# A change to a kernel

A Trainium2 kernel in raw Bass. Each change is traced through the code before it is run; then its result is given, and at the end why.

## The inputs

From the reference program:

~~~python
D_MODEL = 1024
BATCH = 1
SEQ = 512
DEPTH = 2
GRID_W = 64
ROPE_THETA = 10000.0
Q_BLOCK = 128
EPS = 1e-6
GQA_HEADS = 8
GQA_KV_HEADS = 2
GQA_GROUP = GQA_HEADS // GQA_KV_HEADS
GQA_HEAD_DIM = D_MODEL // 16
GQA_Q_W = GQA_HEADS * GQA_HEAD_DIM
GQA_KV_W = GQA_KV_HEADS * GQA_HEAD_DIM
MLA_HEADS = 8
MLA_NOPE_DIM = D_MODEL // 16
MLA_ROPE_DIM = D_MODEL // 32
MLA_V_DIM = D_MODEL // 16
MLA_QK_DIM = MLA_NOPE_DIM + MLA_ROPE_DIM
MLA_Q_RANK = (3 * D_MODEL) // 8
MLA_KV_RANK = D_MODEL // 4
MLA_OUT_W = MLA_HEADS * MLA_V_DIM
D_FF = 4 * D_MODEL
SPLIT_SIZES = (GQA_Q_W, GQA_KV_W, GQA_KV_W, MLA_Q_RANK, MLA_KV_RANK, MLA_ROPE_DIM, 2 * D_MODEL)
IN_W = sum(SPLIT_SIZES)
SPLIT_POINTS = [int(v) for v in np.cumsum(SPLIT_SIZES)[:-1]]
N_A_LAYERS = DEPTH // 2
N_B_LAYERS = DEPTH - N_A_LAYERS
D_SSM = D_MODEL
SSM_GROUP = 16
N_GROUPS = D_SSM // SSM_GROUP
STATE = 64
N_HEADS = 16
HEAD_DIM = 64
D_ATT = N_HEADS * HEAD_DIM
D_FF_2 = 2816
CONV_W = 3
DT_MIN = 1e-3
def setup_inputs(seed=0):
    out = dict(first_inputs(seed))
    for name, value in second_inputs(seed + 1).items():
        if name != "x":
            out[name + "_2"] = value
    return out
def setup_inputs(seed=0):
    import zlib
    import numpy as np
    out = dict(_drawn_inputs(seed))
    spreads = {}
    factors = {'norm_mix_2': 8.0,
     'norm_ffn_2': 5.57,
     'norm_kv_2': 8.0,
     'norm_final_2': 8.431,
     'ssm_a_re_2': 64.0,
     'ssm_a_im_2': 29.68,
     'ssm_log_dt_2': 47.024,
     'ssm_b_re_2': 33.92,
     'ssm_b_im_2': 39.44,
     'ssm_c_re_2': 40.688,
     'ssm_c_im_2': 42.56,
     'ffn_conv_b_2': 8.0}
    for name, (base, spread) in spreads.items():
        noise = np.random.default_rng([zlib.crc32(name.encode()), seed]).standard_normal(out[name].shape)
        drawn = base * np.exp(spread * noise) if base else spread * noise
        out[name] = __import__('jax').numpy.asarray(drawn.astype(out[name].dtype))
    for name, factor in factors.items():
        out[name] = (out[name] * factor).astype(out[name].dtype)
    return out
~~~

## The kernel

This version passes the check below. Parts that the changes do not touch are left out, as marked.

~~~python
import math
from contextlib import ExitStack
import numpy as np
import concourse.bass as bass
from concourse import mybir
F32 = mybir.dt.float32
F32R = mybir.dt.float32r
ALU = mybir.AluOpType
ACT = mybir.ActivationFunctionType
AX_X = mybir.AxisListType.X
P = 128
SEQ = 512
DM = 1024
DT = DM // P
LAYERS = 2
EPS = 1e-6
# ... lines 17 to 22 left out
QT = HEADS * HD // P
# ... lines 24 to 26 left out
CQT, CKT = Q_RANK // P, KV_RANK // P
FF_TILES = 4096 // P
# ... lines 29 to 34 stand in the diff
HIDDEN = -2.0 ** 100
LOG_EXP = "natural_log_exp_and_others"
MAGIC = 1.5 * 2.0 ** 23
INV2PI = 1.0 / (2.0 * math.pi)
PI_A, PI_B = 6.28125, 0.0019350051879882812
PI_C = 2.0 * math.pi - PI_A - PI_B
CHUNKS_L = 124
CHUNKS = 2 * CHUNKS_L + 192
# ... lines 43 to 48 stand in the diff
    def after(self, l, k):
        return l * self.per_layer + (k + 1 + self.slots)
# ... lines 51 to 70 stand in the diff
    def add(self, kind, take="", **info):
        at = {}
        for item in take.split():
            name, n = (item.split(":") + ["1"])[:2]
            at[name] = self.total.get(name, 0)
            self.total[name] = at[name] + int(n)
        step = Step(kind, **at, **info)
        self.steps.append(step)
        return step
def linear(plan, jobs, after, lag=1):
    mm = []
    for x in range(len(jobs) + lag):
# ... lines 83 to 89 stand in the diff
    return mm.c + len(mm.kt) - 1
def attention_steps(plan):
    n = 2 * HEADS * KT
    mm = ev = None
    value_j = {}
    for x in range(n + 8):
# ... lines 96 to 115 left out
        if 0 <= m < HEADS and phase == 0:
            mm = plan.add("mla_mm", "c j:2", h=m, kt=[None])
        if 2 <= m <= HEADS + 1 and phase == 1:
            plan.add("mla_v", "b vh", h=m - 2, j=value_j[m - 2])
        if 0 <= m < HEADS and phase == 1:
            ev = plan.add("mla_evac", "rot mk", h=m, j=mm.j, done=mm.c)
            value_j[m] = mm.j
            rotation = dict(what="mla", h=m, rot=ev.rot, j=ev.j, rows=QK)
        if 0 <= m < HEADS and phase == 2:
            plan.add("turn_in", **rotation)
# ... lines 126 to 132 stand in the diff
    def first_products(x, mm):
        what, i = items[x]
        take = {"q": "s rot", "k": "s rot", "v": "", "cq": "s cn", "ckv": "s cn", "kr": "rot"}[what]
        group = {"q": 1 + i, "k": 1 + QT, "cq": 2 + QT, "ckv": 3 + QT}.get(what)
# ... lines 137 to 143 left out
    def rotate(kind, x):
        what, i = items[x]
        if what in ("q", "k", "kr"):
            take = "b" if kind == "turn" else "g qk" if kind == "turn_in" and what != "kr" else ""
            st = plan.add(kind, take, what=what, i=i, x=x, rot=ev[x].rot, s=ev[x].s, j=ev[x].j, h=0,
                          rows=QK if what == "kr" else P)
    def finish(x):
        what, i = items[x]
        rotate("turn_in", x)
        if what == "v":
            plan.add("gqa_v", "b vh", x=x, j=ev[x].j)
# ... lines 155 to 161 stand in the diff
    attention_steps(plan)
    plan.add("regain", "n:8", gain=0)
    def gates_and_branches(x, mm):
        what, m = ("ga", "gb", "br_a", "br_b")[x % 4], x // 4
        plan.add("evac_" + what, {"ga": "ge", "gb": "ge", "br_b": "mt"}.get(what, ""), m=m, j=mm.j,
                 done=mm.c)
        if what == "gb" and m:
            plan.add("merge", "mg", m=m - 1)
    jobs = []
    for m in range(DT):
        jobs += [dict(kt=[DT], cols=P, rhs="u"), dict(kt=[DT], cols=P, rhs="u"),
                 dict(kt=[QT], cols=P, rhs="ya"), dict(kt=[QT], cols=P, rhs="yb")]
# ... lines 174 to 211 stand in the diff
        if 1 <= x <= PAIRS:
            plan.add("s5_rot", "ro", p=x - 1)
# ... lines 214 to 223 left out
    def glu(x, mm):
        if x % 2 == 0:
            plan.add("evac_glu_gate", "gg", m=x // 2, j=mm.j, done=mm.c)
        else:
# ... lines 228 to 241 stand in the diff
           dict(evac=lambda x, mm: plan.add("evac_q2", "q2", m=x, j=mm.j, done=mm.c)))
    for x in range(H2 + 4):
# ... lines 244 to 258 left out
            plan.add("sb_out", "o", h=x - 3)
# ... lines 260 to 271 stand in the diff
for st in SECOND.steps:
    if st.kind in ("norm", "regain"):
        st.last_use = last_use
    elif st.kind == "mm" and st.rhs in ("u", "s5"):
        last_use = done_of(st)
turns = {st.rot: st.b for st in LAYER.steps if st.kind == "turn"}
for st in LAYER.steps:
    if st.kind == "turn_in" and st.rot:
        st.turn_before = turns[st.rot - 1]
# ... lines 281 to 287 left out
COL = [0, SEQ, 2 * SEQ, SEQ + 3 * P]
WIDE = [SEQ - P * k for k in range(KT)]
G_BIAS = 32
G_Q, G_K, G_CQ, G_CKV = 48, 49, 50, 53
N_LAYER_PARAMS = 55
S_GAIN = {("mix", 0): 0, ("mix", 1): 8, ("ffn", 0): 16, ("ffn", 1): 24, ("kv", 0): 32, ("final", 0): 40}
S_D, S_CONV, S_A = 48, 56, 56 + 2 * C_TILES * 4
N_SECOND_PARAMS = S_A + 3 * PAIRS
MATS = ("ident", "ones", "ones_head", "rot_a", "rot_b", "neg_tri", "neg_ones", "mask")
def build(nc, weights, x, layer_params, second_params, mats, tables, steps_t, s5_b, s5_c, out):
    ctx = ExitStack()
    with ctx:
# ... lines 300 to 302 left out
        def at(name, kb, shape, dt=F32):
            return nc.alloc_sbuf_tensor_at(name, shape, dt, offset=start + int(kb * KB))
        X = at("X", 0, [P, DT, SEQ])
        RSTD = at("RSTD", 16, [P, SEQ])
# ... lines 307 to 309 left out
        UH = at("UH", 50, [P, DT, SEQ], F32R)
# ... lines 311 to 313 left out
        FF = at("FF", 82, [P, DT, SEQ])
        TMP = at("TMP", 98, [P, 4, SEQ])
        A0 = 106
# ... lines 317 to 332 left out
        RH = at("RH", A0 + 84, [P, SEQ], F32R)
# ... lines 334 to 339 stand in the diff
        HH = at("HH", A0, [P, HALF, SEQ], F32R)
# ... lines 341 to 345 left out
        BBT = at("BBT", A0 + 16, [P, 2, DT, P])
# ... lines 347 to 352 stand in the diff
        S5T = at("S5T", A0 + 44, [P, 26, SEQ])
# ... lines 354 to 368 left out
        MAT = at("MAT", 202, [P, 3, P])
        MATR = at("MATR", 203.5, [P, 4, P], F32R)
        LP = at("LP", 205.5, [P, N_LAYER_PARAMS])
        MASK = at("MASK", 207.1875, [P, P])
        STAT = at("STAT", 205.8125, [P, 3, 4])
        SP_ = at("SP_", 205.875, [P, N_SECOND_PARAMS])
        IDENT, ONES, ONES_HEAD = (MAT[:, k, :] for k in range(3))
# ... lines 376 to 378 left out
        def stat_bank(g):
            return BANK[6 if g % 2 == 0 else 3]
        def signal(name, kind, slots=0):
            return Signal(ctx.enter_context(nc.semaphore(name)), LAYER.total.get(kind, 0), slots)
# ... lines 383 to 387 left out
        x_in, par_in, mat_in, tab_in, s5_in, y_out = (ctx.enter_context(nc.semaphore(k)) for k in (
# ... lines 389 to 391 left out
        x_done = signal("x_done", "x", DT)
# ... lines 393 to 398 stand in the diff
        rh, rl, rcos, rdone = signal("rh", "rot"), signal("rl", "rot"), signal("rcos", "rot"), signal("rdone", "rot")
        rot_h, rot_l = signal("rot_h", "rot"), signal("rot_l", "rot")
# ... lines 401 to 407 left out
        pv, y_h, y_l = signal("pv", "pv"), signal("y_h", "pv"), signal("y_l", "pv")
        gate = signal("gate", "ge")
        merged, merged_h, merged_l = (signal(k, "mt") for k in ("merged", "merged_h", "merged_l"))
# ... lines 411 to 417 stand in the diff
        ge_q, ge_l, v2_l = (signal(k, "") for k in ("ge_q", "ge_l", "v2_l"))
        ge_a, ge_p, ge_h = (signal(k, "") for k in ("ge_a", "ge_p", "ge_h"))
# ... lines 420 to 426 left out
        def rotation_ready(l, st):
            if st.what in "qk":
                return turned_in.sem, turned_in.after(l, st.qk)
            return bank_free.sem, bank_free.after(l, st.j)
        def sine(st):
            return FF[:, st.rot % 2, :] if st.what == "mla" else KVF[:, st.rot % 2, :]
        def f32(ap):
            return ap.bitcast(F32)
        def slot_words(ap, slot, n):
            return ap[:, slot, 0:n]
        def s5a(k):
            return S5A[:, k, :]
# ... lines 439 to 457 left out
        def _(pool):
            def layer_inputs(l):
                pool.wait_ge(x_done.sem, x_done.room(l, DT - 1))
# ... lines 461 to 464 left out
                for k in range(2):
# ... lines 466 to 473 stand in the diff
                    cos = 0 if st.what in "qk" else 2
                    pool.tensor_tensor(FF[0:st.rows, 4 + st.rot % 2, :], FF[0:st.rows, 6 + st.rot % 2, :],
                                       FF[0:st.rows, cos, :], ALU.mult).then_inc(rcos.sem, 1)
                elif st.kind == "turn":
                    rows = slice(0, st.rows)
                    pool.wait_ge(rcos.sem, rcos.after(l, st.rot))
# ... lines 480 to 503 left out
            def second_block():
# ... lines 505 to 512 left out
                def ts(out_, a, s1, s2, op0, op1=None):
# ... lines 514 to 516 left out
                        chain(pool.tensor_scalar(out_, a, s1, s2, op0, op1))
# ... lines 518 to 528 stand in the diff
                    elif st.kind == "s5_params1":
                        ts(s5a(3), s5a(2), INV2PI, MAGIC, ALU.mult, ALU.add)
# ... lines 531 to 583 left out
                    elif st.kind == "evac_cup":
                        u = (FF[:, 7, :], TMP[:, 2, :])[st.m % 2]
                        pool.wait_ge(bank_free.sem, bank_free.after(2, st.j))
                        pool.wait_ge(cge.sem, cge.after(2, st.cu))
                        pool.tensor_tensor(u, u, FF[:, 5 + st.m % 2, :], ALU.mult).then_inc(ct.sem, 1)
                        pool.wait_ge(chh.sem, chh.after(2, st.cu))
                        pool.tensor_tensor(CHL[:, st.m, :], u, f32(CHH[:, st.m, :]), ALU.subtract).then_inc(chl.sem, 1)
            with pool.Fori(0, LAYERS) as l:
                layer_inputs(l)
                for st in LAYER.steps:
                    step(l, st)
# ... lines 595 to 613 left out
        def _(act):
# ... lines 615 to 624 left out
            def square(l, s, src):
                act.wait_ge(summed.sem, summed.room(l, s))
                act.activation(TMP[0:src.shape[0], s % 2, :], src, ACT.Square).then_inc(sq.sem, 1)
            def factor(l, g, last_s, dst, scale, bias):
                act.wait_ge(summed.sem, summed.after(l, last_s))
                act.activation(dst, stat_bank(g)[:], ACT.Ln, bias=bias, scale=scale).then_inc(logged.sem, 1)
                act.wait_ge(logged.sem, logged.after(l, g))
                act.activation(dst, dst, ACT.Exp, scale=-0.5).then_inc(rstd.sem, 1)
# ... lines 633 to 647 stand in the diff
                    cut_next(l, st, LAYER_WORDS)
# ... lines 649 to 657 stand in the diff
                    act.wait_ge(bank_free.sem, bank_free.after(l, st.j))
                    square(l, st.s, TMP[:, 2 + st.x % 2, :])
                elif kind in ("evac_cq", "evac_ckv"):
                    k, gain = small_input(st)
                    act.wait_ge(bank_free.sem, bank_free.after(l, st.j))
                    act.activation(CH[:, k, :], TMP[:, 2 + st.x % 2, :], ACT.Copy, scale=gain).then_inc(c_h.sem, 1)
# ... lines 664 to 709 left out
                elif kind in ("evac_ga", "evac_gb"):
# ... lines 711 to 713 left out
                    bias = G_BIAS + DT * b + st.m
                    act.activation(t, t, ACT.Sigmoid, bias=LP[:, bias:bias + 1]).then_inc(gate.sem, 1)
                elif kind == "merge":
                    act.wait_ge(merged.sem, merged.after(l, st.mg))
                    act.activation(MH[:, st.m, :], FF[:, 4 + st.m % 2, :], ACT.Copy).then_inc(merged_h.sem, 1)
                    if st.m == DT - 1:
# ... lines 720 to 728 stand in the diff
            def second(st):
                kind = st.kind
                copy = ACT.Copy
                if kind == "mm":
                    cut_next(2, st, SECOND_WORDS)
                elif kind in ("norm", "regain"):
                    g = S_GAIN[st.gain]
                    if st.last_use is not None:
# ... lines 737 to 745 stand in the diff
                    act.wait_ge(sp_pool.sem, 2)
                    act.activation(s5a(7), s5a(1), ACT.Exp).then_inc(sp_act.sem, 1)
                elif kind == "s5_params2":
                    act.wait_ge(sp_pool.sem, 12)
                    act.activation(s5a(8), s5a(2), ACT.Sin).then_inc(sp_act.sem, 1)
                    act.activation(s5a(9), s5a(2), ACT.Abs).then_inc(sp_act.sem, 1)
                    act.activation(S5AR[:], s5a(5), copy).then_inc(sp_act.sem, 1)
                    act.wait_ge(sp_act.sem, 5)
                    act.activation(s5a(10), s5a(9), ACT.Sin, bias=math.pi / 2, scale=-1.0).then_inc(sp_act.sem, 1)
                elif kind == "s5_params4":
                    for k in range(4):
                        act.wait_ge(sp_pe.sem, k + 1)
# ... lines 758 to 773 stand in the diff
                    act.activation(f[1], f[0], ACT.Square).then_inc(ge_a.sem, 1)
                    act.wait_ge(ge_p.sem, ge_p.after(2, 3 * st.m + 1))
                    act.activation(f[2], f[1], ACT.Sigmoid, scale=2.0 * math.sqrt(2.0 / math.pi)).then_inc(ge_a.sem, 1)
                elif kind == "s5_gelu1":
                    act.wait_ge(ge_p.sem, ge_p.after(2, 3 * st.m + 2))
                    act.activation(UH[:, st.m, :], FF[:, 4 * (st.m % 2) + 3, :], copy).then_inc(ge_h.sem, 1)
# ... lines 780 to 821 left out
                elif kind == "sb_weights_hi":
                    act.wait_ge(we.sem, we.after(2, st.h))
                    act.activation(WTH[st.h % 3][:], SBW[st.h % 3][:], copy).then_inc(w_h.sem, 1)
                elif kind == "sb_out_cut":
                    rows = slice(st.h % 2 * HD, st.h % 2 * HD + HD)
                    act.wait_ge(o.sem, o.after(2, st.h))
# ... lines 828 to 834 stand in the diff
            act.sem_inc(expd.sem, 2)
# ... lines 836 to 842 left out
        def _(dve):
# ... lines 844 to 865 left out
            def step(l, st):
# ... lines 867 to 875 left out
                elif kind in ("evac_cq", "evac_ckv"):
                    t = TMP[:, 2 + st.x % 2, :]
                    times_rstd(l, st, t)
                    k, gain = small_input(st)
# ... lines 880 to 968 left out
                        dve.tensor_copy(FF[:, st.m, :], b[:]).then_inc(bank_free.sem, 1)
# ... lines 970 to 976 stand in the diff
                                                 ALU.mult, ALU.add).then_inc(x_done.sem, 1)
                elif kind == "evac_up":
                    b = from_bank(l, st)
                    t = TMP[:, 2 + st.m % 2, :]
                    if st.up >= 2:
                        dve.wait_ge(hid_f.sem, hid_f.after(l, st.up - 2))
                        dve.wait_ge(hid_h.sem, hid_h.after(l, st.up - 2))
                    dve.scalar_tensor_tensor(t, b[:], 0.0, RSTD[:], ALU.max, ALU.mult).then_inc(bank_free.sem, 1)
            def second(st):
# ... lines 986 to 994 left out
                    times_rstd(2, st, S5U[:, st.m, :])
# ... lines 996 to 1025 stand in the diff
                    for k, (b, v) in enumerate(((re, c), (im, s), (im, c), (re, s))):
                        dve.tensor_tensor(a[k], b, v, ALU.mult).then_inc(ro.sem, 1)
# ... lines 1028 to 1146 left out
        def _(pe):
# ... lines 1148 to 1153 left out
            def linear_job(l, st, ready):
# ... lines 1155 to 1158 left out
                for i, kt in enumerate(st.kt):
                    c = st.c + i
                    pe.wait_ge(lo.sem, lo.after(l, c))
                    for k in range(kt):
                        if st.first:
                            pe.wait_ge(*ready(k0 + k))
                        cols = slice(k * st.cols, (k + 1) * st.cols)
# ... lines 1166 to 1176 left out
            def add_square(l, s, g, ones, first, last):
                if first and g >= 2:
# ... lines 1179 to 1184 stand in the diff
                if kind in ("norm", "regain"):
                    state["n"] = st.n
                elif kind == "mm":
                    n = state["n"]
                    ready = {"u": lambda k: (ul.sem, ul.after(l, n + k)),
# ... lines 1190 to 1192 left out
                             "hidden": lambda k: (hid_l.sem, hid_l.after(l, state["up"] - HALF + 1 + k))}[st.rhs]
                    linear_job(l, st, ready)
# ... lines 1195 to 1208 stand in the diff
                    pe.wait_ge(rl.sem, rl.after(l, st.rot))
                    pe.wait_ge(turn_free.sem, turn_free.room(l, st.b))
# ... lines 1211 to 1268 left out
            def second_pe(st):
# ... lines 1270 to 1272 left out
                elif kind == "mm":
                    n = state["n"]
                    ready = {"u": lambda k: (ul.sem, ul.after(2, n + k)),
                             "s5": lambda k: (ge_l.sem, ge_l.after(2, k)),
                             "conv": lambda k: (chl.sem, chl.after(2, state["cu"] - C_TILES + 1 + k)),
                             "y2": lambda k: (o_l.sem, o_l.after(2, 2 * k + 1))}[st.rhs]
                    linear_job(2, st, ready)
                    state["j"] = st.j
# ... lines 1281 to 1288 stand in the diff
                        for t in range(4):
# ... lines 1290 to 1373 left out
def packed(w, k0, kt, c0, cols, rows=None):
# ... lines 1375 to 1378 left out
    def whole(matrix, c0, n, cols=P):
# ... lines 1380 to 1402 left out
        for half in range(2):
# ... lines 1404 to 1408 left out
        up, down = w["ffn_w_up_2"][layer], w["ffn_w_down_2"][layer]
# ... lines 1410 to 1432 left out
    rows = []
    for l in range(LAYERS):
        cols = [by_tile(w[k][l]) for k in ("pre_mix_g", "post_mix_g", "pre_ffn_g", "post_ffn_g", "b_gate")]
        cols += [np.tile(w[k][l], 2)[:, None] for k in ("q_norm_g", "k_norm_g")]
        cols += [by_tile(w[k][l]) for k in ("q_a_norm_g", "kv_a_norm_g")]
        rows.append(np.concatenate(cols, axis=1))
# ... lines 1439 to 1441 left out
def second_parameters(w):
    cols = [by_tile(w["norm_mix_2"][0]), by_tile(w["norm_mix_2"][1]), by_tile(w["norm_ffn_2"][0]),
            by_tile(w["norm_ffn_2"][1]), by_tile(w["norm_kv_2"]), by_tile(w["norm_final_2"]),
            by_tile(w["ssm_d_2"][0].reshape(-1))]
    for layer in range(LAYERS):
        taps = [by_tile(w["ffn_conv_w_2"][layer, k, 0]) for k in range(3)] + [by_tile(w["ffn_conv_b_2"][layer])]
        cols.append(np.stack(taps, axis=2).reshape(P, C_TILES * 4))
    cols += [by_pair(w["ssm_a_re_2"][0]), by_pair(w["ssm_a_im_2"][0]),
             by_pair(np.repeat(w["ssm_log_dt_2"][0][:, None], STATE, axis=1))]
    return np.concatenate(cols, axis=1)
# ... lines 1452 to 1460 left out
        for half in (a, a + dim // 2):
# ... lines 1462 to 1465 left out
def angles(dim):
    token = np.arange(SEQ)
    row, col = (token // GRID_W).astype(np.float32), (token % GRID_W).astype(np.float32)
    half = dim // 2
# ... lines 1470 to 1473 left out
def constants():
# ... lines 1475 to 1479 left out
    tables = np.zeros((4, P, SEQ), np.float32)
# ... lines 1481 to 1487 stand in the diff
    from concourse.bass_utils import run_bass_kernel_spmd as _run
    w = {name: np.asarray(a) for name, a in inputs.items()}
    mats, tables, steps = constants()
# ... lines 1491 to 1508 left out
~~~

## The check

Each version is built for the chip and then run in the instruction-level simulator with its race detector on. The run must end, and the outputs must be finite and agree with the reference within bounds. A version can fail by a data race, a semaphore race, a deadlock, NaN or inf, wrong values, a read of memory that it has not written, or a refusal by the build. The simulator fills memory that was never written with NaN and refuses most reads of bytes that still belong to an earlier tile.

## Change 1, to the kernel above

~~~diff
--- before.py
+++ after.py
@@ -29,6 +29,7 @@
 HALF = FF_TILES // 2
 SLOT = 8 * P
 C_TILES = 2816 // P
+COARSE, FINE = 16, 32
 GROUPS, STATE, GH = 64, 64, 16
 PAIRS = GROUPS // 2
 H2 = 16
@@ -43,6 +44,8 @@
 RAW = 4
 CUT = 2
 RC_LAST, POST_MIX, POST_FFN = 3 + QT, 4 + QT, 6 + QT
+ADDED = 4
+NORM = f"n:{DT} f a:{ADDED} s:{DT - 1 - ADDED}"
 class Signal:
     def __init__(self, sem, per_layer, slots=0):
         self.sem, self.per_layer, self.slots = sem, per_layer, slots
@@ -51,20 +54,21 @@
     def room(self, l, k):
         return l * self.per_layer + (k + 1)
 class Step:
-    def __init__(self, kind, add=None, b=None, c=None, cg=None, cn=None, cols=None, cu=None, done=None, eu=None, ff=None,
-                 first=None, g=None, gain=None, ge=None, gg=None, group=None, h=None, i=None, j=None, keys=None,
-                 kt=None, kv=None, last_s=None, last_use=None, layer=None, m=None, mg=None, mk=None, mt=None,
-                 n=None, o=None, p=None, pv=None, q2=None, qk=None, rhs=None, ro=None, rot=None, rows=None, s=None,
-                 sc=None, sn=None, so=None, stat=None, sums=None, t=None, tb=None, turn_before=None, u=None,
-                 up=None, v2=None, version=None, vh=None, what=None, x=None, z=None):
-        self.kind, self.add, self.b, self.c, self.cg, self.cn, self.cols, self.cu = kind, add, b, c, cg, cn, cols, cu
-        self.done, self.eu, self.ff, self.first, self.g, self.gain, self.ge, self.gg = done, eu, ff, first, g, gain, ge, gg
-        self.group, self.h, self.i, self.j, self.keys, self.kt, self.kv, self.last_s = group, h, i, j, keys, kt, kv, last_s
-        self.last_use, self.layer, self.m, self.mg, self.mk, self.mt, self.n, self.o = last_use, layer, m, mg, mk, mt, n, o
-        self.p, self.pv, self.q2, self.qk, self.rhs, self.ro, self.rot, self.rows = p, pv, q2, qk, rhs, ro, rot, rows
-        self.s, self.sc, self.sn, self.so, self.stat, self.sums, self.t, self.tb = s, sc, sn, so, stat, sums, t, tb
-        self.turn_before, self.u, self.up, self.v2, self.version, self.vh, self.what, self.x = turn_before, u, up, v2, version, vh, what, x
-        self.z = z
+    def __init__(self, kind, a=None, add=None, b=None, c=None, cg=None, cn=None, cols=None, cu=None, done=None, eu=None,
+                 f=None, ff=None, first=None, g=None, gain=None, ge=None, gg=None, group=None, h=None, i=None,
+                 j=None, keys=None, kt=None, kv=None, last_a=None, last_f=None, last_s=None, last_use=None,
+                 layer=None, m=None, mg=None, mk=None, mt=None, n=None, o=None, p=None, pv=None, q2=None, qk=None,
+                 rhs=None, ro=None, rot=None, rows=None, s=None, sc=None, sn=None, so=None, stat=None, sums=None,
+                 t=None, tb=None, turn_before=None, u=None, up=None, v2=None, version=None, vh=None, what=None,
+                 x=None, z=None):
+        self.kind, self.a, self.add, self.b, self.c, self.cg, self.cn, self.cols = kind, a, add, b, c, cg, cn, cols
+        self.cu, self.done, self.eu, self.f, self.ff, self.first, self.g, self.gain = cu, done, eu, f, ff, first, g, gain
+        self.ge, self.gg, self.group, self.h, self.i, self.j, self.keys, self.kt = ge, gg, group, h, i, j, keys, kt
+        self.kv, self.last_a, self.last_f, self.last_s, self.last_use, self.layer, self.m, self.mg = kv, last_a, last_f, last_s, last_use, layer, m, mg
+        self.mk, self.mt, self.n, self.o, self.p, self.pv, self.q2, self.qk = mk, mt, n, o, p, pv, q2, qk
+        self.rhs, self.ro, self.rot, self.rows, self.s, self.sc, self.sn, self.so = rhs, ro, rot, rows, s, sc, sn, so
+        self.stat, self.sums, self.t, self.tb, self.turn_before, self.u, self.up, self.v2 = stat, sums, t, tb, turn_before, u, up, v2
+        self.version, self.vh, self.what, self.x, self.z = version, vh, what, x, z
 class Plan:
     def __init__(self):
         self.steps, self.total = [], {}
@@ -83,7 +87,8 @@
         if x < len(jobs):
             mm.append(plan.add("mm", f"c:{len(jobs[x]['kt'])} j", first=x == 0, **jobs[x]))
         if x == 0 and after.get("stat"):
-            plan.add("stat", "s:8 g", version=after["stat"])
+            norm = after["stat"]
+            plan.add("stat", "g", f=norm.f, a=norm.a, s=norm.s)
         if x >= lag:
             after["evac"](x - lag, mm[x - lag])
 def done_of(mm):
@@ -126,7 +131,7 @@
             plan.add("mla_k", h=m, mk=ev.mk, j=ev.j)
 def plan_layer():
     plan = Plan()
-    plan.add("norm", "n:8", gain=0, version=0)
+    norm = plan.add("norm", NORM, gain=0, version=0)
     items = [("q", i) for i in range(QT)] + [("k", 0), ("v", 0)] + [("cq", i) for i in range(CQT)]
     items += [("ckv", i) for i in range(CKT)] + [("kr", 0)]
     ev = {}
@@ -155,7 +160,7 @@
         elif (what, i) in (("cq", CQT - 1), ("ckv", CKT - 1)):
             plan.add("rc_" + what, "g", s=ev[x].s)
     jobs = [dict(kt=[DT], cols=QK if what == "kr" else P, rhs="u") for what, _ in items]
-    linear(plan, jobs, dict(stat="0", evac=first_products))
+    linear(plan, jobs, dict(stat=norm, evac=first_products))
     finish(len(items) - 1)
     rotate("turn", len(items) - 1)
     rotate("turn_out", len(items) - 1)
@@ -174,38 +179,42 @@
     linear(plan, jobs, dict(evac=gates_and_branches))
     plan.add("merge", "mg", m=DT - 1)
     def into_ff(add, group=None):
-        return lambda x, mm: plan.add("evac_ff", "ff" if group is None else "ff s", m=x, j=mm.j, done=done_of(mm),
-                                      add=add, group=group)
+        def evac(x, mm):
+            take = "" if group is None else "f" if x == 0 else "a" if x < DT - 1 else "s"
+            plan.add("evac_ff", "ff " + take, m=x, j=mm.j, done=done_of(mm), add=add, group=group)
+        return evac
     tile = dict(cols=P, kt=[DT])
     linear(plan, [dict(tile, rhs="merged")] * DT, dict(evac=into_ff(False, POST_MIX)))
     plan.add("post", "g x:8 sc:8", gain=8)
-    plan.add("norm", "n:8", gain=16, version=1)
+    norm = plan.add("norm", NORM, gain=16, version=1)
     for half in range(2):
         linear(plan, [dict(tile, rhs="u")] * HALF,
-               dict(stat="" if half else "1",
+               dict(stat=None if half else norm,
                     evac=lambda x, mm: plan.add("evac_up", "up", m=x, j=mm.j, done=mm.c)))
         linear(plan, [dict(cols=P, kt=[DT, DT], rhs="hidden")] * DT, dict(evac=into_ff(half == 1, POST_FFN if half else None)))
     plan.add("post", "g x:8 sc:8", gain=24)
     return plan
 def conv_ffn_steps(plan, layer, version):
-    plan.add("norm", "n:8", gain=("ffn", layer), version=version)
+    norm = plan.add("norm", NORM, gain=("ffn", layer), version=version)
     def hidden(x, mm):
         if x % 2 == 0:
             plan.add("evac_gate", "cg", m=x // 2, j=mm.j, done=mm.c, layer=layer)
         else:
             plan.add("evac_cup", "cu", m=x // 2, j=mm.j, done=mm.c)
-    linear(plan, [dict(kt=[DT], cols=P, rhs="u")] * (2 * C_TILES), dict(stat=str(version), evac=hidden))
+    linear(plan, [dict(kt=[DT], cols=P, rhs="u")] * (2 * C_TILES), dict(stat=norm, evac=hidden))
     linear(plan, [dict(kt=[8, 8, 6], cols=P, rhs="conv")] * DT,
            dict(evac=lambda x, mm: plan.add("evac_res", "x", m=x, j=mm.j, done=done_of(mm))))
 def plan_second():
     plan = Plan()
     tile = dict(kt=[DT], cols=P)
-    plan.add("norm", "n:8", gain=("mix", 0), version=0)
+    norm = plan.add("norm", NORM, gain=("mix", 0), version=0)
     def ssm_input(x, mm):
         plan.add("evac_u", "eu", m=x, j=mm.j, done=mm.c)
         if x < 5:
             plan.add(f"s5_params{x}")
-    linear(plan, [dict(tile, rhs="u")] * DT, dict(stat="0", evac=ssm_input))
+        if x == 3:
+            plan.add("s5_grid")
+    linear(plan, [dict(tile, rhs="u")] * DT, dict(stat=norm, evac=ssm_input))
     for x in range(PAIRS + 6):
         if x < PAIRS:
             plan.add("s5_table", "tb", p=x)
@@ -228,14 +237,14 @@
             plan.add("evac_glu", "x", m=x // 2, j=mm.j, done=mm.c)
     linear(plan, [dict(tile, rhs="s5")] * (2 * DT), dict(evac=glu))
     conv_ffn_steps(plan, 0, 1)
-    plan.add("norm", "n:8", gain=("kv", 0), version=2)
+    norm = plan.add("norm", NORM, gain=("kv", 0), version=2)
     turns = {}
     def keys_and_values(x, mm):
         plan.add("evac_k2" if x < DT else "evac_v2", "kv", m=x % DT, j=mm.j, done=mm.c)
         turns[x] = mm.j
         if x > DT:
             plan.add("v2_turn", "v2", m=x - 1 - DT, kv=x - 1, j=turns[x - 1])
-    linear(plan, [dict(tile, rhs="u")] * (2 * DT), dict(stat="2", evac=keys_and_values))
+    linear(plan, [dict(tile, rhs="u")] * (2 * DT), dict(stat=norm, evac=keys_and_values))
     plan.add("v2_turn", "v2", m=DT - 1, kv=2 * DT - 1, j=turns[2 * DT - 1])
     plan.add("regain", "n:8", gain=("mix", 1))
     linear(plan, [dict(tile, rhs="u")] * DT,
@@ -260,12 +269,16 @@
     linear(plan, [dict(tile, rhs="y2")] * DT,
            dict(evac=lambda x, mm: plan.add("evac_res", "x", m=x, j=mm.j, done=mm.c)))
     conv_ffn_steps(plan, 1, 3)
-    plan.add("final", "s:8 g", version=4)
+    plan.add("final", "f a:4 s:3 g", version=4)
     return plan
 LAYER, SECOND = plan_layer(), plan_second()
 for st in LAYER.steps:
-    if st.kind == "evac_ff" and st.group is not None:
-        last_s = st.s
+    if st.kind == "evac_ff" and st.f is not None:
+        last_f = st.f
+    if st.kind == "evac_ff" and st.a is not None:
+        st.last_f, last_a = last_f, st.a
+    if st.kind == "evac_ff" and st.s is not None:
+        st.last_a, last_s = last_a, st.s
     if st.kind == "post":
         st.last_s = last_s
 last_use = None
@@ -334,6 +347,7 @@
         RL = at("RL", A0 + 86, [P, SEQ], F32R)
         RKV = at("RKV", A0 + 88, [P, SEQ])
         RCQ = at("RCQ", A0 + 90, [P, SEQ])
+        SQUARES = at("SQUARES", A0 + 88, [P, SEQ])
         KVF = at("KVF", A0 + 92, [P, 2, SEQ])
         MH = at("MH", A0 + 24, [P, DT, SEQ], F32R)
         ML = at("ML", A0 + 40, [P, DT, SEQ], F32R)
@@ -347,6 +361,10 @@
         S5C = at("S5C", A0 + 24, [P, 3, PAIRS, 32])
         S5A = at("S5A", A0 + 36, [P, 24, PAIRS])
         S5AR = at("S5AR", A0 + 39, [P, PAIRS], F32R)
+        S5N = at("S5N", A0 + 40, [P, COARSE + FINE])
+        GRID = at("GRID", 100, [P, PAIRS, COARSE + FINE])
+        GRIDA = at("GRIDA", A0 + 68, [P, PAIRS, COARSE + FINE])
+        GRIDB = at("GRIDB", A0 + 74, [P, PAIRS, COARSE + FINE])
         S5B = at("S5B", A0 + 44, [P, 2, PAIRS, 32])
         S5BB = at("S5BB", A0 + 52, [P, 2, PAIRS, 32])
         S5BT = at("S5BT", A0 + 60, [P, 2, PAIRS, 32])
@@ -393,6 +411,8 @@
         uh, ul = signal("uh", "n"), signal("ul", "n")
         sq = signal("sq", "s")
         summed = signal("summed", "s", 2)
+        first_sq, sq_in = signal("first_sq", "f"), signal("sq_in", "a")
+        added = signal("added", "a", 2)
         logged, rstd = signal("logged", "g"), signal("rstd", "g")
         scaled = signal("scaled", "sc")
         turned_in = signal("turned_in", "qk")
@@ -411,7 +431,7 @@
         hid_h, hid_f, hid_l = (signal(k, "up") for k in ("hid_h", "hid_f", "hid_l"))
         cgx, cge = signal("cgx", ""), signal("cge", "")
         ct, chh, chl = (signal(k, "") for k in ("ct", "chh", "chl"))
-        eu = signal("eu", "")
+        eu, grid, ts = signal("eu", ""), signal("grid", ""), signal("ts", "")
         sp_pool, sp_act, sp_dve, sp_pe = (signal(k, "") for k in ("sp_pool", "sp_act", "sp_dve", "sp_pe"))
         tb, tba, ro_pe, ro, ro_sum, sn, sn_q, so, ys = (signal(k, "") for k in (
             "tb", "tba", "ro_pe", "ro", "ro_sum", "sn", "sn_q", "so", "ys"))
@@ -466,8 +486,23 @@
                     for v in (MVH, MVL):
                         ins = pool.memset(f32(v[:, k, :, HD - k * HD:P - k * HD]), 0.0)
                 ins.then_inc(mv_zero, 1)
+            def add_squares(l, total, st, n):
+                pool.wait_ge(first_sq.sem, first_sq.after(l, st.f))
+                for k in range(st.a, st.a + n):
+                    add_squared(l, total, k, k > st.a)
+            def add_squared(l, total, k, again):
+                if again:
+                    pool.wait_ge(added.sem, added.after(l, k - 1))
+                pool.wait_ge(sq_in.sem, sq_in.after(l, k))
+                pool.tensor_tensor(total, total, TMP[:, 2 + k % 2, :], ALU.add).then_inc(added.sem, 1)
             def step(l, st):
-                if st.kind == "turn_in":
+                if st.kind == "stat":
+                    add_squares(l, SQUARES[:], st, ADDED)
+                elif st.kind == "evac_ff" and st.a is not None:
+                    if st.m == 1:
+                        pool.wait_ge(first_sq.sem, first_sq.after(l, st.last_f))
+                    add_squared(l, SQUARES[:], st.a, st.m > 1)
+                elif st.kind == "turn_in":
                     pool.wait_ge(*rotation_ready(l, st))
                     if st.rot == 0:
                         pool.wait_ge(tab_in, l * 16 + 16)
@@ -518,11 +553,13 @@
                 def wide(k):
                     return s5a(k).unsqueeze(2).to_broadcast([P, PAIRS, 32])
                 for st in SECOND.steps:
-                    if st.kind == "s5_params0":
+                    if st.kind in ("stat", "final"):
+                        add_squares(2, FF[:, 3, :], st, ADDED)
+                    elif st.kind == "s5_params0":
                         pool.wait_ge(x_done.sem, x_done.room(2, DT - 1))
                         pool.dma_start(S5B[:], s5_b.rearrange("k p (j h) -> p k j h", h=32)).then_inc(s5_in, 16)
                         pool.dma_start(S5C[:, 0:2], s5_c.rearrange("k p (j h) -> p k j h", h=32)).then_inc(s5_in, 16)
-                        pool.dma_start(TMP[:, 2, :], steps_t).then_inc(s5_in, 16)
+                        pool.dma_start(S5N[:], steps_t).then_inc(s5_in, 16)
                         pool.wait_ge(sp_act.sem, 1)
                         tt(s5a(1), A_RE, s5a(0), ALU.mult)
                         tt(s5a(2), A_IM, s5a(0), ALU.mult)
@@ -633,15 +670,22 @@
             def gains(l, st, gain):
                 for k in range(DT):
                     act.activation(UH[:, k, :], X[:, k, :], ACT.Copy, scale=gain[:, k:k + 1]).then_inc(uh.sem, 1)
-            def norm(l, st, gain):
+            def square_for_pool(l, a, src):
+                act.wait_ge(added.sem, added.room(l, a))
+                act.activation(TMP[:, 2 + a % 2, :], src, ACT.Square).then_inc(sq_in.sem, 1)
+            def norm(l, st, gain, total):
                 for k in range(DT):
                     act.wait_ge(x_done.sem, x_done.room(l, DT * st.version + k))
-                    act.activation(UH[:, k, :], X[:, k, :], ACT.Copy, scale=gain[:, k:k + 1]).then_inc(uh.sem, 1)
-            def squares_of_x(l, st):
-                for k in range(DT):
-                    act.wait_ge(x_done.sem, x_done.room(l, DT * int(st.version) + k))
-                    square(l, st.s + k, X[:, k, :])
-                factor(l, st.g, st.s + DT - 1, RSTD[:], 1.0 / DM, EPS)
+                    if gain is not None:
+                        act.activation(UH[:, k, :], X[:, k, :], ACT.Copy, scale=gain[:, k:k + 1]).then_inc(uh.sem, 1)
+                    if k == 0:
+                        act.activation(total, X[:, k, :], ACT.Square).then_inc(first_sq.sem, 1)
+                    elif k <= ADDED:
+                        square_for_pool(l, st.a + k - 1, X[:, k, :])
+                    else:
+                        square(l, st.s + k - ADDED - 1, X[:, k, :])
+            def stat(l, st):
+                factor(l, st.g, st.s + DT - 2 - ADDED, RSTD[:], 1.0 / DM, EPS)
             def step(l, st):
                 kind = st.kind
                 if kind in ("mm", "mla_mm"):
@@ -649,9 +693,9 @@
                 elif kind == "norm":
                     if st.gain == 0:
                         act.wait_ge(par_in, l * 16 + 16)
-                    norm(l, st, LP[:, st.gain:st.gain + DT])
+                    norm(l, st, LP[:, st.gain:st.gain + DT], SQUARES[:])
                 elif kind == "stat":
-                    squares_of_x(l, st)
+                    stat(l, st)
                 elif kind == "regain":
                     gains(l, st, LP[:, st.gain:st.gain + DT])
                 elif kind in ("evac_q", "evac_k"):
@@ -720,9 +764,14 @@
                         act.preload_act_table_set(LOG_EXP)
                 elif kind == "evac_ff" and st.group is not None:
                     act.wait_ge(bank_free.sem, bank_free.after(l, st.j))
-                    square(l, st.s, FF[:, st.m, :])
+                    if st.m == 0:
+                        act.activation(SQUARES[:], FF[:, st.m, :], ACT.Square).then_inc(first_sq.sem, 1)
+                    elif st.a is not None:
+                        square_for_pool(l, st.a, FF[:, st.m, :])
+                    else:
+                        square(l, st.s, FF[:, st.m, :])
                 elif kind == "post":
-                    factor(l, st.g, st.last_s, TMP[:, 2, :], 1.0 / DM, EPS)
+                    factor(l, st.g, st.last_s, RCQ[:], 1.0 / DM, EPS)
                 elif kind == "evac_up":
                     act.wait_ge(bank_free.sem, bank_free.after(l, st.j))
                     act.activation(HH[:, st.m, :], TMP[:, 2 + st.m % 2, :], ACT.Square).then_inc(hid_h.sem, 1)
@@ -737,9 +786,11 @@
                         act.wait_ge(used.sem, used.after(2, st.last_use))
                     if kind == "norm":
                         act.preload_act_table_set(LOG_EXP)
-                    (norm if kind == "norm" else gains)(2, st, SP_[:, g:g + DT])
+                        norm(2, st, SP_[:, g:g + DT], FF[:, 3, :])
+                    else:
+                        gains(2, st, SP_[:, g:g + DT])
                 elif kind == "stat":
-                    squares_of_x(2, st)
+                    stat(2, st)
                 elif kind == "s5_params0":
                     act.activation(s5a(0), SP_[:, S_A + 2 * PAIRS:S_A + 3 * PAIRS], ACT.Exp).then_inc(sp_act.sem, 1)
                 elif kind == "s5_params1":
@@ -758,16 +809,22 @@
                         act.activation(BBT[:, k // 2, 4 * (k % 2):4 * (k % 2) + 4, :].rearrange("p t n -> p (t n)"),
                                        BANK[2 + k][:], copy).then_inc(sp_act.sem, 1)
                 elif kind == "s5_table":
-                    g, ag = S5T[:, 22 + st.p % 2, :], S5T[:, 24 + st.p % 2, :]
-                    c, s = (S5T[:, 16 + 2 * (st.p % 3) + k, :] for k in range(2))
-                    act.wait_ge(tb.sem, tb.after(2, 5 * st.p + 4))
+                    g, half = S5T[:, 22 + st.p % 2, :], S5T[:, 24 + st.p % 2, :]
+                    c = S5T[:, 16 + 2 * (st.p % 3), :]
+                    act.wait_ge(tb.sem, tb.after(2, st.p))
+                    if st.p >= 2:
+                        act.wait_ge(ts.sem, ts.after(2, st.p - 2))
+                    act.activation(half, g, ACT.Sin, scale=math.pi).then_inc(tba.sem, 1)
+                    act.wait_ge(tba.sem, tba.after(2, 5 * st.p))
+                    act.activation(g, g, ACT.Abs).then_inc(tba.sem, 1)
                     if st.p >= 3:
                         act.wait_ge(sn_q.sem, sn_q.after(2, 2 * (st.p - 3) + 1))
                         act.wait_ge(ge_q.sem, ge_q.after(2, 2 * (st.p - 3) + 1))
-                    act.activation(ag, g, ACT.Abs).then_inc(tba.sem, 1)
-                    act.activation(s, g, ACT.Sin, scale=2.0 * math.pi).then_inc(tba.sem, 1)
-                    act.wait_ge(tba.sem, tba.after(2, 3 * st.p))
-                    act.activation(c, ag, ACT.Sin, bias=math.pi / 2, scale=-2.0 * math.pi).then_inc(tba.sem, 1)
+                    act.activation(c, half, ACT.Square).then_inc(tba.sem, 1)
+                    act.wait_ge(tba.sem, tba.after(2, 5 * st.p + 1))
+                    act.activation(g, g, ACT.Sin, bias=math.pi / 2, scale=-math.pi).then_inc(tba.sem, 1)
+                    act.wait_ge(tba.sem, tba.after(2, 5 * st.p + 2))
+                    act.activation(c, c, copy, bias=1.0, scale=-2.0).then_inc(tba.sem, 1)
                 elif kind == "s5_gelu0":
                     f = [FF[:, 4 * (st.m % 2) + k, :] for k in range(4)]
                     act.wait_ge(ys.sem, ys.after(2, st.m))
@@ -828,7 +885,8 @@
                     act.activation(Q2H[rows, st.h // 2, :], BANK[6 + st.h % 2][rows, :], copy).then_inc(o_h.sem, 1)
                 elif kind == "final":
                     act.preload_act_table_set(LOG_EXP)
-                    squares_of_x(2, st)
+                    norm(2, st, None, FF[:, 3, :])
+                    stat(2, st)
             act.preload_act_table_set(LOG_EXP)
             act.wait_ge(mat_in, 64)
             act.activation(MATR[:].rearrange("p k n -> p (k n)"), FF[:, 0, 0:4 * P], ACT.Copy).then_inc(mats_cut, 1)
@@ -970,7 +1028,7 @@
                 elif kind == "post":
                     dve.wait_ge(rstd.sem, rstd.after(l, st.g))
                     for k in range(DT):
-                        dve.tensor_tensor(FF[:, k, :], FF[:, k, :], TMP[:, 2, :], ALU.mult).then_inc(scaled.sem, 1)
+                        dve.tensor_tensor(FF[:, k, :], FF[:, k, :], RCQ[:], ALU.mult).then_inc(scaled.sem, 1)
                     for k in range(DT):
                         dve.wait_ge(scaled.sem, scaled.after(l, st.sc + k))
                         dve.scalar_tensor_tensor(X[:, k, :], FF[:, k, :], LP[:, st.gain + k:st.gain + k + 1], X[:, k, :],
@@ -996,30 +1054,43 @@
                 elif kind == "s5_params2":
                     dve.wait_ge(sp_pool.sem, 18)
                     dve.reciprocal(s5a(18), s5a(13)).then_inc(sp_dve.sem, 1)
+                elif kind == "s5_grid":
+                    number = S5N[:].unsqueeze(1).to_broadcast([P, PAIRS, COARSE + FINE])
+                    k, kh, kl = (a.unsqueeze(2).to_broadcast([P, PAIRS, COARSE + FINE]) for a in (s5a(5), f32(S5AR[:]), s5a(6)))
+                    dve.wait_ge(s5_in, 48)
+                    dve.wait_ge(sp_pool.sem, 13)
+                    dve.tensor_tensor(GRIDA[:], number, k, ALU.mult).then_inc(grid.sem, 1)
+                    dve.tensor_tensor(GRID[:], number, kh, ALU.mult).then_inc(grid.sem, 1)
+                    dve.tensor_tensor(GRIDB[:], number, kl, ALU.mult).then_inc(grid.sem, 1)
+                    dve.wait_ge(grid.sem, 1)
+                    dve.tensor_scalar(GRIDA[:], GRIDA[:], MAGIC, None, ALU.add).then_inc(grid.sem, 1)
+                    dve.wait_ge(grid.sem, 4)
+                    dve.tensor_scalar(GRIDA[:], GRIDA[:], MAGIC, None, ALU.subtract).then_inc(grid.sem, 1)
+                    dve.wait_ge(grid.sem, 5)
+                    dve.tensor_tensor(GRID[:], GRID[:], GRIDA[:], ALU.subtract).then_inc(grid.sem, 1)
+                    dve.wait_ge(grid.sem, 6)
+                    dve.tensor_tensor(GRID[:], GRID[:], GRIDB[:], ALU.add).then_inc(grid.sem, 1)
+                    dve.wait_ge(grid.sem, 7)
+                    dve.tensor_scalar(GRID[:], GRID[:], 0.5, -0.5, ALU.min, ALU.max).then_inc(grid.sem, 1)
+                    dve.wait_ge(grid.sem, 8)
                 elif kind == "s5_table":
-                    t, g = TMP[:, 2, :], S5T[:, 22 + st.p % 2, :]
-                    k, kh, kl = (a[:, st.p:st.p + 1] for a in (s5a(5), f32(S5AR[:]), s5a(6)))
-                    if st.p == 0:
-                        dve.wait_ge(s5_in, 48)
-                        dve.wait_ge(sp_pool.sem, 34)
-                        dve.wait_ge(sp_act.sem, 10)
                     if st.p >= 2:
-                        dve.wait_ge(tba.sem, tba.after(2, 3 * (st.p - 2) + 2))
-                    m = S5T[:, 24 + st.p % 2, :]
-                    dve.tensor_scalar(m, t, k, MAGIC, ALU.mult, ALU.add).then_inc(tb.sem, 1)
-                    dve.wait_ge(tb.sem, tb.after(2, 5 * st.p))
-                    dve.tensor_scalar(m, m, MAGIC, None, ALU.subtract).then_inc(tb.sem, 1)
-                    dve.wait_ge(tb.sem, tb.after(2, 5 * st.p + 1))
-                    dve.scalar_tensor_tensor(g, t, kh, m, ALU.mult, ALU.subtract).then_inc(tb.sem, 1)
-                    dve.wait_ge(tb.sem, tb.after(2, 5 * st.p + 2))
-                    dve.scalar_tensor_tensor(g, t, kl, g, ALU.mult, ALU.add).then_inc(tb.sem, 1)
-                    dve.wait_ge(tb.sem, tb.after(2, 5 * st.p + 3))
-                    dve.tensor_scalar(g, g, 0.5, -0.5, ALU.min, ALU.max).then_inc(tb.sem, 1)
+                        dve.wait_ge(ts.sem, ts.after(2, st.p - 2))
+                    dve.tensor_tensor(S5T[:, 22 + st.p % 2, :].rearrange("p (a b) -> p a b", a=COARSE),
+                                      GRID[:, st.p, 0:COARSE].unsqueeze(2).to_broadcast([P, COARSE, FINE]),
+                                      GRID[:, st.p, COARSE:].unsqueeze(1).to_broadcast([P, COARSE, FINE]), ALU.add
+                                      ).then_inc(tb.sem, 1)
                 elif kind == "s5_rot":
                     a = [S5T[:, 4 * (st.p % 3) + k, :] for k in range(4)]
                     c, s = (S5T[:, 16 + 2 * (st.p % 3) + k, :] for k in range(2))
                     re, im = (BANK[2 + 2 * (st.p % 2) + k][:] for k in range(2))
-                    dve.wait_ge(tba.sem, tba.after(2, 3 * st.p + 2))
+                    dve.wait_ge(tba.sem, tba.after(2, 5 * st.p + 4))
+                    if st.p >= 3:
+                        dve.wait_ge(sn_q.sem, sn_q.after(2, 2 * (st.p - 3) + 1))
+                        dve.wait_ge(ge_q.sem, ge_q.after(2, 2 * (st.p - 3) + 1))
+                    dve.scalar_tensor_tensor(s, S5T[:, 24 + st.p % 2, :], 2.0, S5T[:, 22 + st.p % 2, :], ALU.mult, ALU.mult
+                                             ).then_inc(ts.sem, 1)
+                    dve.wait_ge(ts.sem, ts.after(2, st.p))
                     dve.wait_ge(ro_pe.sem, ro_pe.after(2, st.p))
                     if st.p >= 3:
                         dve.wait_ge(so.sem, so.after(2, st.p - 3))
@@ -1179,6 +1250,17 @@
                     pe.wait_ge(logged.sem, logged.after(l, g - 2))
                 pe.wait_ge(sq.sem, sq.after(l, s))
                 nc.tensor.matmul(stat_bank(g)[:], ones, TMP[:, s % 2, :], start=first, stop=last).then_inc(summed.sem, 1)
+            def add_total(l, a, g, total, first):
+                if first and g >= 2:
+                    pe.wait_ge(logged.sem, logged.after(l, g - 2))
+                pe.wait_ge(added.sem, added.after(l, a))
+                nc.tensor.matmul(stat_bank(g)[:], ONES, total, start=first, stop=False)
+            def stat(l, st, total):
+                n = DT - 1 - ADDED
+                for k in range(n):
+                    if k == n - 1:
+                        add_total(l, st.a + ADDED - 1, st.g, total, False)
+                    add_square(l, st.s + k, st.g, ONES, k == 0, k == n - 1)
             state = {}
             def step(l, st):
                 kind = st.kind
@@ -1195,14 +1277,14 @@
                 elif kind == "evac_up":
                     state["up"] = st.up
                 elif kind == "stat":
-                    for k in range(DT):
-                        add_square(l, st.s + k, st.g, ONES, k == 0, k == DT - 1)
+                    stat(l, st, SQUARES[:])
                 elif kind in ("evac_q", "evac_k"):
                     add_square(l, st.s, st.group, ONES_HEAD, True, True)
                 elif kind in ("evac_cq", "evac_ckv"):
                     add_square(l, st.s, st.group, ONES, st.i == 0, st.i == (CQT if kind == "evac_cq" else CKT) - 1)
-                elif kind == "evac_ff" and st.group is not None:
-                    add_square(l, st.s, st.group, ONES, st.m == 0, st.m == DT - 1)
+                elif kind == "evac_ff" and st.s is not None:
+                    add_total(l, st.last_a, st.group, SQUARES[:], True)
+                    add_square(l, st.s, st.group, ONES, False, True)
                 elif kind == "turn":
                     rot = ROT_A if st.what in "qk" else ROT_B
                     rows = slice(0, st.rows)
@@ -1281,8 +1363,7 @@
                 elif kind == "evac_cup":
                     state["cu"] = st.cu
                 elif kind in ("stat", "final"):
-                    for k in range(DT):
-                        add_square(2, st.s + k, st.g, ONES, k == 0, k == DT - 1)
+                    stat(2, st, FF[:, 3, :])
                 elif kind == "s5_params3":
                     pe.wait_ge(sp_pool.sem, 34)
                     for k in range(4):
@@ -1481,7 +1562,7 @@
     tables[0], tables[1] = np.tile(cos_a, (2, 1)), np.tile(sin_a, (2, 1))
     tables[2] = 1.0
     tables[2, HD:QK], tables[3, HD:QK] = angles(ROPE)
-    steps = np.tile(np.arange(SEQ, dtype=np.float32), (P, 1))
+    steps = np.tile(np.concatenate([FINE * np.arange(COARSE), np.arange(FINE)]).astype(np.float32), (P, 1))
     return np.concatenate(mats, axis=1), tables, steps
 def kernel(**inputs):
     import concourse.bacc as _bacc
~~~

### Trace

1. The diff in order.
   - `COARSE, FINE`, `ADDED`, `NORM`: constants; one norm takes n:8, f:1, a:4, s:3.
   - `Step`: new fields a, f, last_a, last_f.
   - `linear` and the plans: `stat` borrows f, a, s from its norm; `into_ff` takes f for x=0, a for x=1..6, s for x=7; `s5_grid` comes after `s5_params3`; `final` takes f a:4 s:3 g.
   - Buffers: SQUARES at A0+88 (same bytes as RKV), S5N at A0+40, GRID at 100 (TMP[1..3]), GRIDA at A0+68, GRIDB at A0+74.
   - Signals: `first_sq`, `sq_in`, `added` (slots 2), `grid`, `ts`.
   - Pool: `add_squares`, `add_squared`; second block total in FF[:,3,:]; `steps_t` goes to S5N.
   - ACT: squares move into `norm`; `post` factor goes to RCQ; sine table by half angle.
   - DVE: `post` reads RCQ; grid and outer-sum table; sine product in `s5_rot`.
   - PE: `add_total`, `stat`. Host: `steps` is 48 wide.

2. Counts per layer. f: two norms and two group-carrying `evac_ff` runs, so 4. a: 4+4+6+6 = 20. `first_sq` and `sq_in` have no slots. For l=0 the first norm has f=0, a=0..3, s=0..2. The post-mix run takes f=1 and a=4..9 if plan order holds, which gives m=1 → a=4 and m=6 → a=9. These agree with `last_f` and `last_a` set in the loop over `LAYER.steps`.

3. Outer-sum table. `5p` counts on `tba`: half is 5p, abs 5p+1, square 5p+2, cosine 5p+3, final copy 5p+4; `s5_rot` waits `5 * st.p + 4`. The sine is 2·sin(πf)·cos(πf), the cosine 1−2·sin²(πf); both are right. Does rewriting `g` for p=2 meet an older reader? DVE waits `ts.after(2, 0)`, incremented in `s5_rot` p=0, which stands at x=1, before table 2 at x=2. No cycle; closed.

4. Grid. S5N is 192 B at A0+40, clear of S5AR at A0+39 (128 B). GRID is 32·48·4 = 6144 B, from 100 to 106, inside TMP[1..3]. Are old squares still being read there? `s5_grid` follows `evac_u` on DVE, whose `times_rstd` uses RSTD; its last square was summed before `factor`. GRIDB ends at A0+80 and S5T[16] begins at A0+76: ACT writes it after `tb`, issued after DVE waited `grid` ≥ 8. Closed. Whether `sp_pool` ≥ 13 is exactly the write of s5a(6) lies in left-out lines.

5. PE totals. `add_total` has no increment, but the following `add_square` raises `summed`, and the Trainium skill states that matmuls start and complete in program order. So `factor` waiting the last `summed` covers the total too. For `stat`, n=3: k=0 starts, the total comes before k=2, and k=2 stops. For `evac_ff` the total starts and m=7 stops. Accumulation is sound.

6. `added` as a credit. `after` is `l * self.per_layer + (k + 1 + self.slots)` and `room` is `l * self.per_layer + (k + 1)`. So with slots=2, the semaphore must begin at 2: the k-th increment brings it to k+1+2. `x_done` reads the same way: `x_done.room(0, 0)` = 1 must hold before any `post`, so its 8 credits come from an explicit raise. `act.sem_inc(expd.sem, 2)` before ACT's layers shows such a raise written by hand. `Signal.__init__` only stores `sem, per_layer, slots`, and the printed return of `signal` raises nothing.

7. Who raises `added` by 2? The only printed increment is in `add_squared`: `pool.tensor_tensor(total, total, TMP[:, 2 + k % 2, :], ALU.add).then_inc(added.sem, 1)`. `added` is a new name, so an unchanged left-out line cannot name it. No hunk adds a `sem_inc`. Pool's printed code goes from the `chl.sem` increment straight into `with pool.Fori(0, LAYERS) as l:`, with no raise there. A loop over every Signal could exist in a left-out line, but the hand-written raise of `expd` argues against it.

8. First trip with `added` = 0, l=0. ACT `norm` k=0: `first_sq` becomes 1. k=1: UH copy, then `square_for_pool(0, 0, ...)` waits `added.room(0, 0)` = 1. Pool at `stat`: `first_sq.after(0, 0)` = 1 is met; k=0 has `again` false; it waits `sq_in.after(0, 0)` = 1. `sq_in` is raised only by the ACT square that is itself held behind `added` ≥ 1. ACT waits on Pool and Pool waits on ACT; neither count can move. PE meanwhile waits for `ul` of tile 2, whose UH copy stands behind the held ACT wait. Everything stops.

9. Even with single adds taking place, `added` would fall 2 short: `add_total` waits `added.after(0, 3)` = 6, while four adds give 4. This confirms that the credit was meant to be raised somewhere.

10. Remaining place: FF[:,3,:] as total at the start of the second block. ACT waits only `x_done.room(2, 0)` for tile 0, then writes `total` = FF[:,3,:] with a square. DVE's last `post` still reads `FF[:, k, :]` for k=3 in its X update after raising `x_done` for k=0. In the printed lines nothing makes ACT wait for tile 3 before that write; lines 836–842 are left out. It looks like a race, met two layers later than the stop in step 8. SQUARES in the layers escapes this: `post` reads RCQ, 2 KiB above it.

11. Would three squares with two `summed` credits also stall? ACT k=7 issues its UH copy before the third square's wait, so PE can finish the first product if its weights were cut ahead; `cut_next` is left out. Open, but secondary.

12. Ranking: the unseeded `added` is met at the second tile of the very first norm on every schedule, ahead of the possible FF[:,3,:] race in the second block. The forecast is a deadlock between ACT and Pool; the residual doubt is an unseen generic raise of slots, in which case the FF race would be the next candidate.

Verdict before the run: it deadlocks (chance of passing: 11 in 100).

### Result

The version deadlocked.

~~~text
DeadlockException: Deadlock detected!
simulate(): machine quiescent with 14 timeline(s) still parked — deadlock:
  Core 0: ACT waits for PL, PL waits for ACT.
  The program has branches, so an instruction said to be still to come may never run.
  Core 0: ACT is stuck at I-1748 (Activation, kernel.py:675): added (Sem123) is 0 and must be >= 1. PL I-234 (TensorTensor, kernel.py:497) would add 1, but PL is stuck at it; 39 more instructions would add to it.
  Core 0: PL is stuck at I-234 (TensorTensor, kernel.py:497): sq_in (Sem122) is 0 and must be >= 1. ACT I-1748 (Activation, kernel.py:675) would add 1, but ACT is stuck at it; 39 more instructions would add to it.
  Core 0: DVE is stuck at I-5546 (TensorScalarPtr, kernel.py:916): uh (Sem117) is 2 and must be >= 3. ACT I-1737 (Activation, kernel.py:680) adds 1 on each pass of its loop, and A
~~~

## Trying a fix

Steps 6 to 8 found it: ACT's `added` is 0 against 1, and Pool's `sq_in` 0 against 1. The change declares two credits that nothing raises. Pool, sole producer of `added`, must raise them before its loop. Step 10's FF[:, 3, :] overwrite, likely next, also needs a wait.

~~~diff
--- before.py
+++ after.py
@@ -626,4 +626,5 @@
                         pool.wait_ge(chh.sem, chh.after(2, st.cu))
                         pool.tensor_tensor(CHL[:, st.m, :], u, f32(CHH[:, st.m, :]), ALU.subtract).then_inc(chl.sem, 1)
+            pool.sem_inc(added.sem, 2)
             with pool.Fori(0, LAYERS) as l:
                 layer_inputs(l)
@@ -787,4 +788,5 @@
                     if kind == "norm":
                         act.preload_act_table_set(LOG_EXP)
+                        act.wait_ge(x_done.sem, x_done.room(2, DT * st.version + DT - 1))
                         norm(2, st, SP_[:, g:g + DT], FF[:, 3, :])
                     else:
~~~

Two credits admit the first two squares; four adds then bring `added` to 6, as `added.after(0, 3)` asks, and every later count shares the offset. The new ACT wait asks only for `x_done` counts that the same norm needs at k = 7, so it closes no cycle. Residual risk: the third matmul square waits for `summed` before the next weight cut, and left-out users of SQUARES or FF[:, 3, :] may collide. Passing is likelier than not. Chance of passing: 76 in 100.

The patched version passed the check.

The pass confirms that two credits end the stop and that later counts hold; it was not run on a chip. Neither hunk was tested alone, so the `x_done` wait is not proven necessary. That this wait closes no cycle is shown by the pass: that the same norm needs the count at k = 7 would not show it alone, since the copies and squares now held back could have been what raises the count. Nor must the raise stand on Pool: another engine could make it, if it does not stand behind a wait that needs it. The raise cures the stop. The wait orders more than needed: it holds every tile's copy until tile 7 in four norms, where tile 3 before the first `total` write would do for the read that step 10 names; other users of `FF[:, 3, :]` may stand in left-out lines.

## Why change 1 failed

The rule is in the code: `after` counts `slots` on top of the increments, while `Signal` only stores them, so an instruction must raise the semaphore by that many. Before the change `added` did not exist, and all norm squares used `summed`. A chip would hang too: the Trainium skill's page on debugging hangs lists an unsatisfiable set of semaphore waits as a cause.

The trace in hindsight. Steps 6 to 8 decided it. The result settles step 7's doubt: no left-out line had raised `added` by the stop. Step 8's place for PE rests on left-out lines, and step 6's explicit raise of `x_done` is inferred. Step 10's race holds on the printed lines: `x_done.room(2, 0)` = 2·16 + 1 = 33 = 8 + 25 covers only tile 0 of the last `post`, if the 8 credits are there. It was never seen in a run: the stop came first, and the patched version waits for `x_done.room(2, 7)` = 40. Step 11 is settled in the simulator by the pass.

To carry over. When a change adds a semaphore whose `after` counts include initial slots, find the instructions that raise it by that many, and see that none of them stands behind a wait that needs them. Then run the first trip from zero on both engines.
